# A change to a kernel

A Trainium2 kernel in Tile for eight cores. Each change is traced through the code before it is run; then its result is given, and at the end why.

## The reference

~~~python
import math
import jax, jax.numpy as jnp
from jax import lax
import numpy as np
D_MODEL = 1024
BATCH = 1
SEQ = 1024
DEPTH = 1
CHUNK = 64
Q_BLOCK = 128
SB_HEADS = 8
SB_HEAD_DIM = 64
SB_WIDTH = SB_HEADS * SB_HEAD_DIM
CA_HEADS = 8
CA_HEAD_DIM = 64
CA_WIDTH = CA_HEADS * CA_HEAD_DIM
CA_LEFT_CHUNKS = 8
CA_BAND = (CA_LEFT_CHUNKS + 1) * CHUNK
CA_PAD = CA_LEFT_CHUNKS * CHUNK
REL_CLIP = 128
N_REL = 2 * REL_CLIP + 1
IN_COLS = 3 * SB_WIDTH + 3 * CA_WIDTH + 2 * D_MODEL
PEER_HEADS = 8
PEER_N_KEYS = 128
PEER_N_EXPERTS = PEER_N_KEYS * PEER_N_KEYS
PEER_QUERY_DIM = 256
PEER_HALF = PEER_QUERY_DIM // 2
PEER_TOPK = 16
PEER_TOKEN_BLOCK = 128
RMS_EPS = 1e-6
NEG_INF = -1e30
kernel_name = "hybrid_stickbreak_chunkattn_peer"
def rmsnorm(x, g):
    xf = x.astype(jnp.float32)
    y = xf * lax.rsqrt(jnp.mean(xf * xf, axis=-1, keepdims=True) + RMS_EPS)
    return (y * g.astype(jnp.float32)).astype(x.dtype)
def split_in_proj(p):
    widths = (SB_WIDTH,) * 3 + (CA_WIDTH,) * 3 + (D_MODEL, D_MODEL)
    cuts = np.cumsum(widths)[:-1].tolist()
    return jnp.split(p, cuts, axis=-1)
def stick_breaking_attention(q, k, v):
    B, S, H, Dh = q.shape
    scale = 1.0 / math.sqrt(Dh)
    kf = k.astype(jnp.float32)
    vf = v.astype(jnp.float32)
    key_pos = jnp.arange(S)
    def one_block(i):
        start = i * Q_BLOCK
        qb = lax.dynamic_slice_in_dim(q, start, Q_BLOCK, axis=1).astype(jnp.float32)
        z = jnp.einsum('bqhd,bkhd->bhqk', qb, kf) * scale
        qpos = start + jnp.arange(Q_BLOCK)
        causal = (key_pos[None, :] < qpos[:, None])[None, None]
        log_1m = jnp.where(causal, jax.nn.log_sigmoid(-z), 0.0)
        after = lax.cumsum(log_1m, axis=3, reverse=True) - log_1m
        w = jnp.where(causal, jnp.exp(jax.nn.log_sigmoid(z) + after), 0.0)
        return jnp.einsum('bhqk,bkhd->bqhd', w, vf)
    out = lax.map(one_block, jnp.arange(S // Q_BLOCK))
    return jnp.moveaxis(out, 0, 1).reshape(B, S, H, Dh)
def chunked_rel_attention(q, k, v, rel_table):
    B, S, H, Dh = q.shape
    scale = 1.0 / math.sqrt(Dh)
    kp = jnp.pad(k, ((0, 0), (CA_PAD, 0), (0, 0), (0, 0)))
    vp = jnp.pad(v, ((0, 0), (CA_PAD, 0), (0, 0), (0, 0)))
    rel = jnp.arange(CHUNK)[:, None] + CA_PAD - jnp.arange(CA_BAND)[None, :]
    bias = rel_table.astype(jnp.float32)[:, jnp.clip(rel, -REL_CLIP, REL_CLIP) + REL_CLIP]
    def one_chunk(c):
        start = c * CHUNK
        qc = lax.dynamic_slice_in_dim(q, start, CHUNK, axis=1).astype(jnp.float32)
        kb = lax.dynamic_slice_in_dim(kp, start, CA_BAND, axis=1).astype(jnp.float32)
        vb = lax.dynamic_slice_in_dim(vp, start, CA_BAND, axis=1).astype(jnp.float32)
        s = jnp.einsum('bqhd,bkhd->bhqk', qc, kb) * scale + bias[None]
        valid = (start - CA_PAD + jnp.arange(CA_BAND)) >= 0
        s = jnp.where(valid[None, None, None, :], s, NEG_INF)
        p = jax.nn.softmax(s, axis=-1)
        return jnp.einsum('bhqk,bkhd->bqhd', p, vb)
    out = lax.map(one_chunk, jnp.arange(S // CHUNK))
    return jnp.moveaxis(out, 0, 1).reshape(B, S, H, Dh)
def peer_ffn(h, w_query, sub_keys, expert_u, expert_v):
    B, S, D = h.shape
    tokens = h.reshape(B * S // PEER_TOKEN_BLOCK, PEER_TOKEN_BLOCK, D)
    keys_f = sub_keys.astype(jnp.float32)
    def one_block(xb):
        xf = xb.astype(jnp.float32)
        q = (xb @ w_query).astype(jnp.float32).reshape(PEER_TOKEN_BLOCK, PEER_HEADS, 2, PEER_HALF)
        scores = jnp.einsum('thpc,hpnc->thpn', q, keys_f)
        top_v, top_i = lax.top_k(scores, PEER_TOPK)
        cand_v = (top_v[:, :, 0, :, None] + top_v[:, :, 1, None, :]).reshape(
            PEER_TOKEN_BLOCK, PEER_HEADS, PEER_TOPK * PEER_TOPK)
        cand_i = (top_i[:, :, 0, :, None] * PEER_N_KEYS + top_i[:, :, 1, None, :]).reshape(
            PEER_TOKEN_BLOCK, PEER_HEADS, PEER_TOPK * PEER_TOPK)
        best_v, best_pos = lax.top_k(cand_v, PEER_TOPK)
        expert_idx = jnp.take_along_axis(cand_i, best_pos, axis=-1)
        g = jax.nn.softmax(best_v, axis=-1)
        u = expert_u[expert_idx].astype(jnp.float32)
        a = jax.nn.gelu(jnp.einsum('thkd,td->thk', u, xf), approximate=False)
        vsel = expert_v[expert_idx].astype(jnp.float32)
        return jnp.einsum('thk,thkd->td', g * a, vsel).astype(xb.dtype)
    out = lax.map(one_block, tokens)
    return out.reshape(B, S, D)
def setup_float32(seed: int = 0) -> dict:
    key = jax.random.key(0)
    ks = jax.random.split(key, 16)
    f32 = jnp.float32
    nrm = lambda k, shape, s: jax.random.normal(k, shape, f32) * s
    return {
        "x": nrm(ks[0], (BATCH, SEQ, D_MODEL), 1.0),
        "norm_mix": 1.0 + nrm(ks[1], (DEPTH, D_MODEL), 0.02),
        "w_in": nrm(ks[2], (DEPTH, D_MODEL, IN_COLS), D_MODEL ** -0.5),
        "w_sb_proj": nrm(ks[3], (DEPTH, SB_WIDTH, D_MODEL), SB_WIDTH ** -0.5),
        "w_ca_proj": nrm(ks[4], (DEPTH, CA_WIDTH, D_MODEL), CA_WIDTH ** -0.5),
        "ca_rel_bias": nrm(ks[5], (DEPTH, CA_HEADS, N_REL), 0.5),
        "w_out": nrm(ks[6], (DEPTH, D_MODEL, D_MODEL), D_MODEL ** -0.5),
        "norm_ffn": 1.0 + nrm(ks[7], (DEPTH, D_MODEL), 0.02),
        "peer_w_query": nrm(ks[8], (DEPTH, D_MODEL, PEER_HEADS * PEER_QUERY_DIM), D_MODEL ** -0.5),
        "peer_sub_keys": nrm(ks[9], (DEPTH, PEER_HEADS, 2, PEER_N_KEYS, PEER_HALF), PEER_HALF ** -0.5),
        "peer_u": nrm(ks[10], (DEPTH, PEER_N_EXPERTS, D_MODEL), D_MODEL ** -0.5),
        "peer_v": nrm(ks[11], (DEPTH, PEER_N_EXPERTS, D_MODEL), 0.5),
        "norm_final": 1.0 + nrm(ks[12], (D_MODEL,), 0.02),
    }
def reference_float32(x, norm_mix, w_in, w_sb_proj, w_ca_proj, ca_rel_bias, w_out, norm_ffn,
              peer_w_query, peer_sub_keys, peer_u, peer_v, norm_final):
    B, S, _ = x.shape
    for layer in range(DEPTH):
        h = rmsnorm(x, norm_mix[layer])
        proj = h @ w_in[layer]
        q_sb, k_sb, v_sb, q_ca, k_ca, v_ca, gate_sb, gate_ca = split_in_proj(proj)
        sb4 = lambda t: t.reshape(B, S, SB_HEADS, SB_HEAD_DIM)
        ca4 = lambda t: t.reshape(B, S, CA_HEADS, CA_HEAD_DIM)
        o_sb = stick_breaking_attention(sb4(q_sb), sb4(k_sb), sb4(v_sb)).reshape(B, S, SB_WIDTH)
        o_ca = chunked_rel_attention(ca4(q_ca), ca4(k_ca), ca4(v_ca),
                                     ca_rel_bias[layer]).reshape(B, S, CA_WIDTH)
        br_sb = (o_sb.astype(x.dtype) @ w_sb_proj[layer]).astype(jnp.float32)
        br_ca = (o_ca.astype(x.dtype) @ w_ca_proj[layer]).astype(jnp.float32)
        merged = (jax.nn.sigmoid(gate_sb.astype(jnp.float32)) * br_sb
                  + jax.nn.sigmoid(gate_ca.astype(jnp.float32)) * br_ca)
        x = x + merged.astype(x.dtype) @ w_out[layer]
        h2 = rmsnorm(x, norm_ffn[layer])
        x = x + peer_ffn(h2, peer_w_query[layer], peer_sub_keys[layer],
                         peer_u[layer], peer_v[layer])
    return rmsnorm(x, norm_final)
_drawn_inputs = setup_float32
def setup_float32(seed=0):
    import zlib
    import numpy as np
    out = dict(_drawn_inputs(seed))
    spreads = {}
    factors = {}
    for name, (base, spread) in spreads.items():
        noise = np.random.default_rng([zlib.crc32(name.encode()), seed]).standard_normal(out[name].shape)
        drawn = base * np.exp(spread * noise) if base else spread * noise
        out[name] = __import__('jax').numpy.asarray(drawn.astype(out[name].dtype))
    for name, factor in factors.items():
        out[name] = (out[name] * factor).astype(out[name].dtype)
    return out
def setup_inputs():
    return {k: jnp.asarray(v).astype(jnp.bfloat16) for k, v in setup_float32(0).items()}
def reference(**inputs):
    out = reference_float32(**{k: v.astype(jnp.float32) for k, v in inputs.items()})
    return jax.tree.map(lambda v: v.astype(jnp.bfloat16), out)
~~~

## The kernel

This version passes the check below. Parts that the changes do not touch are left out, as marked.

~~~python
import concourse.bass as bass
from concourse import mybir
P = 128
BF = mybir.dt.bfloat16
F32 = mybir.dt.float32
I32 = mybir.dt.int32
ACT = mybir.ActivationFunctionType
OP = mybir.AluOpType
AX = mybir.AxisListType
GROUPS = [list(range(8))]
EPS = 1e-6
NEG = -1e30
RECTS = [(0, 1, 16), (1, 1, 8), (2, 2, 5), (4, 4, 3), (8, 8, 1)]
NCAND = sum(na * nb for _, na, nb in RECTS)
def input_shard_spec():
    ax = ("core_a", "core_b", "hbm")
    return {
        "peer_u": (None, ax, None),
        "peer_v": (None, ax, None),
        "ca_rel_bias": (None, ax, None),
    }
def kernel(tc, ins, outs):
    nc = tc.nc
    with tc.sbuf_pool(name="sb", bufs=1) as sb, tc.psum_pool(name="ps", bufs=1) as ps, tc.tile_pool(
        name="dr", bufs=1, space=bass.MemoryType.DRAM
    ) as dr:
        _body(tc, nc, sb, ps, dr, ins, outs)
class Arena:
    def __init__(self, pool):
        self.pool, self.top = pool, 0
    def take(self, nbytes):
        off = self.top
        self.top += (nbytes + 31) // 32 * 32
        return off
def _body(tc, nc, sb, ps, dr, ins, outs):
    V, S, T, G = nc.vector, nc.scalar, nc.tensor, nc.gpsimd
    arena = Arena(sb)
    def at(off, shape, dt, name):
        return sb.tile(shape, dt, name=name, offset=off)
    def new(shape, dt, name):
        n = 1
        for s in shape[1:]:
            n *= s
        return at(arena.take(n * mybir.dt.size(dt)), shape, dt, name)
    def bank(name, shape=None, dt=F32):
        return ps.tile(shape or [P, 512], dt, name=name, tag="bank", bufs=8)
    def sm(name, shape, dt):
        return bank(name, shape, dt)
    HF = [slice(0, 512), slice(512, 1024)]
    PE_, ACT_, DVE_ = mybir.EngineType.PE, mybir.EngineType.Activation, mybir.EngineType.DVE
    K = 1024
    A32 = arena.take(32 * K)
    B32 = arena.take(32 * K)
    C32 = arena.take(32 * K)
    D32 = arena.take(32 * K)
    E18 = arena.take(18 * K)
    F8 = arena.take(8 * K)
    H8 = arena.take(8 * K)
    R24 = arena.take(24 * K)
    epst = new([P, 2], F32, "epst")
    G.memset(epst[:], EPS)
    def sqrt_table():
        S.activation(out=epst[:, 1:2], in_=epst[:, 0:1], func=ACT.Sqrt)
    X4 = arena.take(4 * K)
    wz = at(X4 + 2 * K, [P, 512], BF, "wz")
    V.memset(wz[:], 0.0)
    def warm(n):
        pw = bank("warm")
        for _ in range(n):
            T.matmul(pw[:], lhsT=wz[:, 0:P], rhs=wz[:], start=True, stop=True)
    warm(6)
    sqrt_table()
    def const(name, base, pattern, cm, op, fill, init):
        t = new([P, P], BF, name)
        G.memset(t[:], init)
        G.affine_select(out=t[:], in_=t[:], pattern=pattern, compare_op=op, fill=fill, base=base, channel_multiplier=cm)
        return t
    ident = const("ident", 0, [[-1, P]], 1, OP.is_equal, 0.0, 1.0)
    flip = const("flip", -127, [[1, P]], 1, OP.is_equal, 0.0, 1.0)
    ntri = const("ntri", 0, [[-1, P]], 1, OP.is_ge, 0.0, -1.0)
    nones = new([P, P], BF, "nones")
    G.memset(nones[:], -1.0)
    iota_c = new([P, P, 4], BF, "iota_c")
    G.iota(iota_c[:], pattern=[[1, P], [0, 4]], base=0, channel_multiplier=0, allow_small_or_imprecise_dtypes=True)
    iota_n = new([P, P], I32, "iota_n")
    G.iota(iota_n[:], pattern=[[1, P]], base=0, channel_multiplier=0)
    iota_a = new([P, 16, 16], BF, "iota_a")
    G.iota(iota_a[:], pattern=[[1, 16], [0, 16]], base=0, channel_multiplier=0, allow_small_or_imprecise_dtypes=True)
    posc = new([P, NCAND], I32, "posc")
    off = 0
    for a0, na, nb in RECTS:
        G.iota(posc[:, off : off + na * nb], pattern=[[16, na], [1, nb]], base=a0 * 16, channel_multiplier=0)
        off += na * nb
    selz = new([P, 240], BF, "selz")
    G.memset(selz[:], 0.0)
    x = ins["x"]
    xs = at(A32, [P, 8, 1024], BF, "xs")
    xown = new([P, 1024], BF, "xown")
    w_in = ins["w_in"][0].rearrange("(k p) c -> p k c", p=P)
    wqkv = at(R24, [P, 8, 384], BF, "wqkv")
    wg = at(R24 + 6 * K, [P, 8, 256], BF, "wg")
    ed = dr.tile([1, 512], BF, name="ed")
    biasE = at(R24 + 16 * K, [P, 384], BF, "biasE")
# ... lines 104 to 112 left out
    for n in range(1, 4, 2):
        nc.sync.dma_start(out=xs[:, n, :], in_=x[0, n * P : (n + 1) * P, :])
    gain8 = new([16, P], BF, "gain8")
    nc.scalar.dma_start(out=gain8[0:8], in_=ins["norm_mix"][0].rearrange("(k p) -> k p", p=P))
    nc.scalar.dma_start(out=gain8[8:16], in_=ins["norm_ffn"][0].rearrange("(k p) -> k p", p=P))
# ... lines 118 to 122 left out
    for b in range(2):
        nc.sync.dma_start(
            out=wg[:, :, b * 128 : b * 128 + 128], in_=w_in[:, :, bass.ds(pid * 128 + 3072 + b * 1024, 128)]
        )
    src = bass.AP(tensor=ed.tensor, offset=ed.offset + 1, ap=[[1, P], [1, 384]])
# ... lines 128 to 130 left out
    for i in range(16):
        m = i if i < 12 else 17 - i
        off = F8 + m * 2 * K if m < 4 else B32 + 16 * K + (m - 4) * 2 * K
        un.append(at(off, [P, 1024], BF, "un"))
    def un_load(i):
        nc.sync.dma_start(out=un[i][:], in_=ins["peer_u"][0, i * P : (i + 1) * P, :])
    for i in range(8):
        un_load(i)
    wproj = at(C32, [P, 8, 1024], BF, "wproj")
    nc.sync.dma_start(out=wproj[0:64], in_=ins["w_sb_proj"][0].rearrange("(s d) n -> d s n", d=64))
    nc.sync.dma_start(out=wproj[64:128], in_=ins["w_ca_proj"][0].rearrange("(s d) n -> d s n", d=64))
    wout = at(C32 + 16 * K, [P, 8, 1024], BF, "wout")
    nc.sync.dma_start(out=wout[:], in_=ins["w_out"][0].rearrange("(k p) c -> p k c", p=P))
    for i in range(8, 12):
        un_load(i)
    keys = at(B32 + 8 * K, [P, 16, P], BF, "keys")
    nc.sync.dma_start(out=keys[:], in_=ins["peer_sub_keys"][0].rearrange("h p n c -> n (h p) c"))
    gmixf = new([P, 8], F32, "gmixf")
    gffnf = new([P, 8], F32, "gffnf")
    ssq = new([P, 12], F32, "ssq")
    rstd = new([P, 12], F32, "rstd")
    def sumsq(on_act, src_, col, rows=slice(0, P)):
        n = src_.shape[-1]
        junk = at(H8 + (4 if on_act else 6) * K, [P, 1024], BF, "junk")
        if on_act:
            S.activation(out=junk[rows, 0:n], in_=src_, func=ACT.Square, accum_out=ssq[rows, col : col + 1])
        else:
            V.tensor_tensor_reduce(
                out=junk[rows, 0:n], in0=src_, in1=src_, scale=1.0, scalar=0.0, op0=OP.mult, op1=OP.add,
                accum_out=ssq[rows, col : col + 1],
            )
    def rs(col, rows=slice(0, P)):
        r = rstd[rows, col : col + 1]
        S.activation(out=r, in_=ssq[rows, col : col + 1], func=ACT.Sqrt, scale=1.0 / 1024, bias=epst[rows, 0:1])
        V.reciprocal(r, r)
        return r
    hT = at(A32 + 16 * K, [P, 8, 1024], BF, "hT")
    qz = at(R24 + 10 * K, [P, 1024], BF, "qz")
    qc = at(X4, [P, 1024], BF, "qc")
    V.memset(qz[64:128], 0.0)
    V.memset(qc[0:64], 0.0)
    kT = at(R24 + 12 * K, [P, 1024], BF, "kT")
    vv = at(R24 + 14 * K, [P, 8, P], BF, "vv")
    def cp(on_act, out, in_):
        if on_act:
            S.activation(out=out, in_=in_, func=ACT.Copy)
        else:
            V.tensor_copy(out, in_)
    def fold(lo, hi, on_act=(2, 5, 7)):
        for k in range(8):
            if k in on_act:
                S.activation(out=wqkv[:, k, lo:hi], in_=wqkv[:, k, lo:hi], func=ACT.Copy, scale=gmixf[:, k : k + 1])
            else:
                V.tensor_scalar(wqkv[:, k, lo:hi], wqkv[:, k, lo:hi], gmixf[:, k : k + 1], None, OP.mult)
    def foldg():
        for k in range(8):
            if k in (2, 5, 7):
                S.activation(out=wg[:, k, :], in_=wg[:, k, :], func=ACT.Copy, scale=gmixf[:, k : k + 1])
            else:
                V.tensor_scalar(wg[:, k, :], wg[:, k, :], gmixf[:, k : k + 1], None, OP.mult)
    def qk(hf, blk, mid=None):
        pq = bank("pq")
        for k in range(8):
            if k == 4 and mid:
                mid()
            T.matmul(pq[:], lhsT=wqkv[:, k, blk * P : (blk + 1) * P], rhs=hT[:, k, HF[hf]], start=k == 0, stop=k == 7)
        return pq
    rbs = at(E18 + 9 * K, [P, 1024], F32, "rbs")
    rhl = new([P, 8], BF, "rhl")
    def scales(hf):
        c = slice(hf * 4, hf * 4 + 4)
        S.activation(out=rstd[:, c], in_=ssq[:, c], func=ACT.Sqrt, scale=1.0 / 1024, bias=epst[:, 0:1])
        V.reciprocal(rstd[:, c], rstd[:, c])
        V.tensor_copy(rhl[:, c], rstd[:, c])
        dg = at(E18 + (13 + hf) * K, [P, 4, P], BF, "dg")
        G.tensor_tensor(
            dg[:], ident[:].unsqueeze(1).to_broadcast([P, 4, P]), rhl[:, c].unsqueeze(2).to_broadcast([P, 4, P]), OP.mult
        )
        return dg
    def spread(hf, dg):
        rb = bank("rb", [P, 4, P])
        T.matmul(rb[:], lhsT=nones[:], rhs=dg[:], start=True, stop=True)
        S.activation(out=rbs[:, HF[hf]], in_=rb[:].rearrange("p n t -> p (n t)"), func=ACT.Copy)
    def qk_out(hf, blk, pq):
        for dst, r in ((kT, slice(0, P)),) if blk else ((qz, slice(0, 64)), (qc, slice(64, P))):
            V.scalar_tensor_tensor(dst[r, HF[hf]], pq[r], (-0.125, -1.0)[blk], rbs[r, HF[hf]], OP.mult, OP.mult)
    def vmm(hf, pv=None, ns=range(4)):
        pv = pv or bank("pv", [P, 4, P])
        for n in ns:
            for k in range(8):
                T.matmul(
                    pv[:, n, :], lhsT=hT[:, k, (hf * 4 + n) * P : (hf * 4 + n + 1) * P], rhs=wqkv[:, k, 256:384], start=k == 0, stop=k == 7
                )
        return pv
    def v_out(hf, pv):
        for n in range(4):
            m = hf * 4 + n
            if True:
                S.activation(out=vv[:, m, :], in_=pv[:, n, :], func=ACT.Copy, scale=rstd[:, m : m + 1])
    def xt(n):
        tp = bank("tp", [P, 8, P], BF)
        for k in range(8):
            T.transpose(tp[:, k, :], xs[:, n, k * P : (k + 1) * P], ident[:])
        return tp
    def xt_out(n, on_act, tp):
        cp(on_act, hT[:, :, n * P : (n + 1) * P], tp[:])
    def ss(n, on_act):
        sumsq(on_act, xs[:, n, :], n)
    keysT = new([P, 16, P], BF, "keysT")
    def keys_mm(i):
        tp = sm("tpk", [P, 8, P], BF)
        for k in range(8):
            T.transpose(tp[:, k, :], keys[:, i * 8 + k, :], ident[:])
        return tp
    UT = [at(D32 + i * 16 * K, [P, 8, 1024], BF, "UT") for i in range(2)]
    def u_mm(i):
        tp = sm("tpu", [P, 8, P], BF)
        for k in range(8):
            T.transpose(tp[:, k, :], un[i][:, k * P : (k + 1) * P], ident[:])
        return tp
    def u_out(i, on_act, tp):
        cp(on_act, UT[i // 8][:, :, (i % 8) * P : (i % 8 + 1) * P], tp[:])
    def u_transpose(i, on_act):
        u_out(i, on_act, u_mm(i))
    sp = at(E18, [P, 36 * P], BF, "sp")
    wst = at(E18 + 9 * K, [P, 36 * P], BF, "wst")
    sps = at(D32 + 16 * K, [P, 28 * P], BF, "sps")
    offs = [sum((8 - j) * P for j in range(kb)) for kb in range(8)]
    offr = [o - 8 * P for o in offs]
    def zmm(z, kb, h, stop, r=slice(0, P)):
        w = min(512, 1024 - kb * P - h * 512)
        c = kb * P + h * 512
        T.matmul(z[:, 0:w], lhsT=kT[r, kb * P : (kb + 1) * P], rhs=qz[r, c : c + w], start=True, stop=stop, skip_group_check=True)
        return w
    def causal(t, o):
        G.affine_select(
            out=t[:, o : o + P], in_=t[:, o : o + P], pattern=[[1, P]], compare_op=OP.is_gt, fill=0.0, base=0, channel_multiplier=-1
        )
    def halves(kb):
        return range(2 if kb < 4 else 1)
    graw = at(B32, [P, 3, 256], F32, "graw")
    rstdh = new([P, 5], F32, "rstdh")
    def bias_flip():
        pb = bank("pb", [P, 3, P])
        for b in range(3):
            T.matmul(pb[:, 2 - b, :], lhsT=biasE[:, b * P : (b + 1) * P], rhs=flip[:], start=True, stop=True)
        V.tensor_copy(biasq[:, 256:640], pb[:].rearrange("p b k -> p (b k)"))
        V.tensor_copy(biasq[:, 0:256].rearrange("p (b k) -> p b k", b=2), pb[:, 0:1, :].to_broadcast([P, 2, P]))
        V.memset(biasq[0:64, 576:640], NEG)
        V.memset(biasq[64:128, 0:64], NEG)
    def gate_mm(j):
        pg = bank("pg")
        for k in range(8):
            T.matmul(pg[:, 0:256], lhsT=hT[:, k, j * P : (j + 1) * P], rhs=wg[:, k, :], start=k == 0, stop=k == 7)
        return pg
    gs_ = at(B32 + 12 * K, [P, 8, 256], BF, "gsend")
    SIG = arena.take(4 * K)
    sig = at(SIG, [P, 8, 2, P], BF, "sig")
    def gate_send():
        with tc.collective(replica_groups=GROUPS, shared_outs=[sig[:]], sems=1) as cc:
            (rcv,) = cc.sems
            inc = cc.remote_dma_broadcast_einops(
                sig[:].rearrange("p r g c -> p r (g c)"), gs_[:], remote_sem=rcv, rearrange="R p S t -> S p R t"
            )
            cc.wait_inc(rcv, inc, acquire=[sig[:]])
    stat = new([P, 5, 8], F32, "stat")
    O = at(R24 + 20 * K, [P, 1024], BF, "O")
    d0 = D32 + 23 * K
    soff = [d0, d0 + 2560, B32 + 4 * K, R24, d0 + 5120, d0 + 7168, B32 + 4 * K + 2560, d0 + 8704]
    sf = [at(soff[j], [P, (min(7 - j, 4) + 1) * P], F32, "sf") for j in range(8)]
    pr = [at(H8 + (j % 3) * 1280, [P, 640], BF, "pr") for j in range(8)]
    prT = [at(H8 + 3840 + (j % 3) * 1280, [P, 5, P], BF, "prT") for j in range(8)]
    s4 = None
    def nblk(j):
        return min(7 - j, 4) + 1
    def ca_far():
        nonlocal s4
        s4 = bank("s4", [P, 4, P])
        for i in range(4):
            m = 7 - i
            T.matmul(s4[:, i, :], lhsT=qc[64:128, m * P : (m + 1) * P], rhs=kT[64:128, m * P : (m + 1) * P], start=True, stop=True)
    def ca_scores(j):
        n = 7 - j
        nb = nblk(j)
        w = min(nb, 4) * P
        c = (n - nb + 1) * P
        s = bank("s")
        T.matmul(s[:, 0:w], lhsT=qc[64:128, n * P : (n + 1) * P], rhs=kT[64:128, c : c + w], start=True, stop=True)
        return s
    def ca_max(j, s):
# ... lines 321 to 326 left out
        if nb == 5:
            V.tensor_tensor_reduce(
                out=sf[j][:, 512:640], in0=s4[:, j, :], in1=biasq[:, 512:640], scale=1.0, scalar=init, op0=OP.add, op1=OP.max, accum_out=m5
            )
            init = m5
        V.tensor_tensor_reduce(
            out=sf[j][:, 0:w], in0=s[:, 0:w], in1=biasq[:, b0 : b0 + w], scale=1.0, scalar=init, op0=OP.add, op1=OP.max, accum_out=m
        )
        V.tensor_scalar(nm, m, -1.0, None, OP.mult)
    def ca_exp(j):
        n = 7 - j
        S.activation(
            out=pr[j][:, 0 : nblk(j) * P], in_=sf[j][:, 0 : nblk(j) * P], func=ACT.Exp, bias=stat[:, 1, n : n + 1], accum_out=stat[:, 2, n : n + 1]
        )
    def ca_scale(j):
        n = 7 - j
        w = nblk(j) * P
        V.reciprocal(stat[:, 3, n : n + 1], stat[:, 2, n : n + 1])
        V.tensor_scalar(pr[j][:, 0:w], pr[j][:, 0:w], stat[:, 3, n : n + 1], None, OP.mult)
    def ca_transposes(j):
        pt = bank("pt", [P, 5, P], BF)
        for b in range(nblk(j)):
            T.transpose(pt[:, b, :], pr[j][:, b * P : (b + 1) * P], ident[:])
        return pt
    def ca_out(j):
        n = 7 - j
        nb = nblk(j)
        for b in range(nb):
            T.matmul(
                po[n // 4][64:128, n % 4 * P : (n % 4 + 1) * P],
                lhsT=vv[:, n - nb + 1 + b, 64:128],
                rhs=prT[j][:, b, :],
                start=b == 0,
                stop=b == nb - 1,
                skip_group_check=True,
            )
    def sb_logw(kb):
        o = offs[kb]
        zs = []
        for h in halves(kb):
            z = bank("zb")
            w = zmm(z, kb, h, False)
            lo = o + h * 512
            T.matmul(z[:, 0:w], lhsT=ntri[:], rhs=sp[:, lo : lo + w], start=False, stop=kb == 7, skip_group_check=True)
            if kb < 7:
                s0 = P if h == 0 else 0
                ro = offr[kb + 1] - P + h * 512
                T.matmul(z[:, s0:w], lhsT=nones[:], rhs=sps[:, ro + s0 : ro + w], start=False, stop=True, skip_group_check=True)
            zs.append((z, lo, w))
        return zs
    def sb_exp(zs):
        for z, lo, w in zs:
            S.activation(out=wst[:, lo : lo + w], in_=z[:, 0:w], func=ACT.Exp)
            if lo in offs:
                causal(wst, lo)
# ... lines 382 to 395 left out
    def sp_sums(kb):
        if kb:
            o, ro, w = offs[kb], offr[kb], 1024 - kb * P
            G.tensor_copy(sps[:, ro : ro + P], sp[:, o : o + P])
            if kb < 7:
                G.tensor_tensor(sps[:, ro + P : ro + w], sp[:, o + P : o + w], sps[:, offr[kb + 1] : offr[kb + 1] + w - P], OP.add)
    def pair(j):
        kb = 7 - j
        zs, sc = [], {}
        for h in halves(kb):
            z = bank("z")
            zs.append((z, zmm(z, kb, h, True, slice(0, 64))))
            if h == 0:
                if j == 0:
                    ca_far()
                else:
                    sc[j - 1] = ca_scores(j - 1)
            elif j == 7:
                sc[7] = ca_scores(7)
        return zs, sc
    def sp_act(kb, zs):
        for h, (z, n) in enumerate(zs):
            lo = offs[kb] + h * 512
            S.activation(out=sp[:, lo : lo + n], in_=z[:, 0:n], func=ACT.Softplus)
            if h == 0:
                causal(sp, lo)
    with tc.manual_schedule(engines={PE_, ACT_, DVE_}):
        t = {n: xt(n) for n in (1, 0)}
        t[3] = xt(3)
        tpw = bank("tpw", [P, 16], BF)
        T.transpose(tpw[:], gain8[:], ident[0:16, 0:16])
        t[2] = xt(2)
        ss(1, True)
# ... lines 429 to 432 left out
        xt_out(3, True, t[3])
        xt_out(2, False, t[2])
        fold(0, 128, (4, 7))
        q0 = qk(0, 0)
        V.tensor_copy(gffnf[:], tpw[:, 8:16])
        fold(128, 256, (4, 6, 7))
        ss(2, True)
        k0 = qk(0, 1)
        ss(3, False)
        fold(256, 384)
        dg0 = scales(0)
        t = [xt(n) for n in range(4, 8)]
        v0 = vmm(0)
        ss(4, True)
        ss(6, False)
        xt_out(4, False, t[0])
        ss(5, True)
        xt_out(5, False, t[1])
        xt_out(6, True, t[2])
        ss(7, True)
        xt_out(7, False, t[3])
        dg1 = scales(1)
        spread(0, dg0)
        q1 = qk(1, 0)
        qk_out(0, 0, q0)
        qk_out(0, 1, k0)
        S.activation(out=epst[:, 1:2], in_=epst[:, 0:1], func=ACT.Softplus)
        V.tensor_scalar(rstdh[:], rstd[:, 3:8], 0.5, None, OP.mult)
        k1 = qk(1, 1, lambda: spread(1, dg1))
        foldg()
        v_out(0, v0)
        qk_out(1, 0, q1)
        qk_out(1, 1, k1)
        bias_flip()
        v1 = vmm(1)
        late_gate = None
        def gate_raw():
            nonlocal late_gate
            if late_gate:
                g, pg = late_gate
                S.activation(out=graw[:, g, :], in_=pg[:, 0:256], func=ACT.Copy, scale=rstd[:, g : g + 1])
                late_gate = None
        ahead = [pair(0), pair(1)]
        for j in range(8):
            kb = 7 - j
            zs, sc_ = ahead.pop(0)
            sp_act(kb, zs)
            if j < 7:
                gate_raw()
            if j == 1:
                v_out(1, v1)
            sp_sums(kb)
            if 1 <= j < 7:
                ahead.append(pair(j + 1))
            g = {1: 0, 2: 1, 4: 2}.get(j)
            if g is not None:
                pg = gate_mm(g)
            elif j == 3:
                tu = u_mm(0)
            for i in sc_:
                ca_max(i, sc_[i])
            if g is not None:
                late_gate = (g, pg)
            elif j == 3:
                u_out(0, False, tu)
        po = [bank("po") for _ in range(2)]
        ca_exp(0)
        gate_raw()
        ca_scale(0)
        order = [6, 5, 4, 3, 2, 1, 0, 7]
        pgs = {}
        for j, kb in enumerate(order):
            if j < 7:
                ca_exp(j + 1)
            zs = sb_logw(kb)
            if j == 0:
                pgs = {i: gate_mm(i) for i in (3, 4, 5)}
            if j in (1, 2):
                pgs[j + 5] = gate_mm(j + 5)
            if j == 0:
                tu = u_mm(1)
            pt = ca_transposes(j)
            sb_exp(zs)
            V.tensor_copy(prT[j][:, 0 : nblk(j), :], pt[:, 0 : nblk(j), :])
            if j < 7:
                ca_scale(j + 1)
            if j == 0:
                u_out(1, False, tu)
            if j == 3:
                S.activation(out=gs_[:, 0:3, :], in_=graw[:], func=ACT.Tanh, scale=0.5)
            if j < 5:
                S.activation(out=gs_[:, j + 3, :], in_=pgs.pop(j + 3)[:, 0:256], func=ACT.Tanh, scale=rstdh[:, j : j + 1])
            if j == 4:
                gate_send()
            if j:
                ca_out(j - 1)
                sb_out(order[j - 1])
        ca_out(7)
        V.tensor_copy(O[:, 0:512], po[0][:])
        sb_out(7)
        S.activation(out=O[:, 512:1024], in_=po[1][:], func=ACT.Copy)
        sqrt_table()
    wq = [at(A32 + i * 16 * K, [P, 8, 1024], BF, "wq") for i in range(2)]
    wqd = ins["peer_w_query"][0].rearrange("(k p) c -> p k c", p=P)
    nc.sync.dma_start(out=wq[0][:], in_=wqd[:, :, 0:1024])
    Or = at(R24 + 22 * K, [P, 8, P], BF, "Or")
    with tc.collective(replica_groups=GROUPS, shared_outs=[Or[:]], sems=1) as cc:
        (rcv,) = cc.sems
        inc = cc.remote_dma_broadcast_einops(
            Or[:], O[:].rearrange("p (s t) -> p s t", s=8), remote_sem=rcv, rearrange="R p S t -> S p R t"
        )
        cc.wait_inc(rcv, inc, acquire=[Or[:]])
    for i in range(2, 7):
        u_transpose(i, i % 2 == 1)
    mg = [at(R24 + (4 + 2 * i) * K, [P, 1024], BF, "mg") for i in range(2)]
    mT = at(R24 + 8 * K, [P, 8, P], BF, "mT")
    py = [bank("py") for _ in range(2)]
    x2 = at(X4, [P, 1024], F32, "x2")
    hx = at(R24 + 18 * K, [P, 1024], BF, "hx2")
    h2o = at(R24 + 22 * K, [P, 8, P], BF, "h2o")
    msq = new([P, 1], F32, "msq")
    def first_half(rows=slice(0, P)):
        V.tensor_scalar(msq[rows], ssq[rows, 8:9], 1.0 / 1024, EPS, OP.mult, OP.add)
    def total_rs(rows=slice(0, P), col=9):
        r = rstd[rows, 10:11]
        S.activation(out=r, in_=ssq[rows, col : col + 1], func=ACT.Sqrt, scale=1.0 / 1024, bias=msq[rows])
        V.reciprocal(r, r)
        return r
    for i in range(12, 16):
        un_load(i)
    with tc.manual_schedule(engines={PE_, ACT_, DVE_}):
        br = []
        for hf in range(2):
            br.append([bank("brs"), bank("brc")])
            for s in range(8):
                for i in range(2):
                    T.matmul(
                        br[hf][i][:],
                        lhsT=Or[i * 64 : (i + 1) * 64, s, :],
                        rhs=wproj[i * 64 : (i + 1) * 64, s, HF[hf]],
                        start=s == 0,
                        stop=s == 7,
                    )
        def merge(hf):
            sl = HF[hf]
            for i in range(2):
                V.scalar_tensor_tensor(
                    mg[i][:, sl].rearrange("p (r c) -> p r c", c=P), sig[:, hf * 4 : hf * 4 + 4, i, :], 1.0,
                    br[hf][i][:].rearrange("p (r c) -> p r c", c=P), OP.add, OP.mult,
                )
            V.tensor_tensor(mg[0][:, sl], mg[0][:, sl], mg[1][:, sl], OP.add)
            tpm = bank("tpm", [P, 4, P], BF)
            for k in range(4):
                T.transpose(tpm[:, k, :], mg[0][:, (hf * 4 + k) * P : (hf * 4 + k + 1) * P], ident[:])
            S.activation(out=mT[:, hf * 4 : hf * 4 + 4, :], in_=tpm[:], func=ACT.Copy)
        def project(h, k0):
            for k in range(k0, k0 + 4):
                T.matmul(py[h][:], lhsT=mT[:, k, :], rhs=wout[:, k, HF[h]], start=k == 0, stop=k == 7)
        merge(0)
        u_transpose(7, True)
        nc.scalar.dma_start(out=wq[1][:], in_=wqd[:, :, 1024:2048])
        tu = u_mm(12)
        project(0, 0)
        merge(1)
        u_out(12, True, tu)
        project(1, 0)
        project(0, 4)
        project(1, 4)
        for hf in range(2):
            V.scalar_tensor_tensor(x2[:, HF[hf]], py[hf][:], 0.5, xown[:, HF[hf]], OP.mult, OP.add)
            sumsq(True, x2[:, HF[hf]], 8 + hf)
        first_half()
        u_transpose(8, False)
        r = total_rs()
        V.tensor_scalar(hx[:, HF[0]], x2[:, HF[0]], r, None, OP.mult)
        S.activation(out=hx[:, HF[1]], in_=x2[:, HF[1]], func=ACT.Copy, scale=r)
        um = [u_mm(9), u_mm(10)]
        km = [keys_mm(i) for i in range(2)]
        tp2 = []
        for k0, k1 in ((0, 4), (4, 6), (6, 8)):
            tp = bank("tp2", [P, k1 - k0, P], BF)
            for k in range(k0, k1):
                T.transpose(tp[:, k - k0, :], hx[:, k * P : (k + 1) * P], ident[:])
            if k1 < 8:
                V.tensor_tensor(h2o[:, k0:k1, :], tp[:], gffnf[:, k0:k1].unsqueeze(2).to_broadcast([P, k1 - k0, P]), OP.mult)
            else:
                for k in range(k0, k1):
                    S.activation(out=h2o[:, k, :], in_=tp[:, k - k0, :], func=ACT.Copy, scale=gffnf[:, k : k + 1])
        um.append(u_mm(11))
        for i in range(2):
            V.tensor_copy(keysT[:, i * 8 : i * 8 + 8, :], km[i][:])
        for i in range(3):
            u_out(9 + i, i != 1, um[i])
    x27 = at(SIG, [16, 1024], F32, "x27")
    nc.sync.dma_start(out=x27[:], in_=x2[112:128])
    h2 = at(E18, [P, 8, 1024], BF, "h2")
    with tc.collective(replica_groups=GROUPS, shared_outs=[h2[:]], sems=1) as cc:
        (rcv,) = cc.sems
        inc = cc.remote_dma_broadcast_einops(
            h2[:], h2o[:].rearrange("p k t -> p (k t)"), remote_sem=rcv, repeat="R p f -> S p R f"
        )
        cc.wait_inc(rcv, inc, acquire=[h2[:]])
    h2v = h2[:].rearrange("p r (k t) -> p r k t", k=8)
    sc = at(R24 + 8 * K, [P, 16, P], F32, "sc")
    def q_part(i):
        pq = bank("pqq", [P, 4, P])
        for h in range(4):
            for k in range(8):
                c = (i % 2 * 4 + h) * P
                T.matmul(pq[:, h, :], lhsT=wq[i // 2][:, k, c : c + P], rhs=h2o[:, k, :], start=k == 0, stop=k == 7)
        qh = at(R24 + i * K, [P, 4, P], BF, "qh")
        ql = at(R24 + 4 * K + i * K, [P, 4, P], BF, "ql")
        S.activation(out=qh[:], in_=pq[:], func=ACT.Copy)
        V.tensor_tensor(ql[:], pq[:], qh[:], OP.subtract)
        return qh, ql
    def score_part(i, q):
        psc = bank("psc", [P, 4, P])
        for h in range(4):
            for x_ in range(2):
# ... lines 652 to 659 left out
        )
    q_ = None
    for i in range(5):
        nq = q_part(i) if i < 4 else None
        if 1 <= i < 4:
            u_transpose(12 + i, True)
        if q_ is not None:
            score_part(i - 1, q_)
        q_ = nq
    av = at(B32, [P, 16, 1024], BF, "av")
    def u_block(i, hfs=(0, 1)):
        for hf in hfs:
            pu = bank("pu")
            for k in range(8):
                T.matmul(
                    pu[:],
                    lhsT=UT[i // 8][:, k, (i % 8) * P : (i % 8 + 1) * P],
                    rhs=h2v[:, hf * 4 : hf * 4 + 4, k, :],
                    start=k == 0,
                    stop=k == 7,
                )
            S.activation(out=av[:, i, HF[hf]], in_=pu[:], func=ACT.Gelu)
    top = new([P, 16, 16], F32, "top")
    for hp in range(16):
        tmp = at(R24 + (hp % 2) * 512, [P, P], F32, "tmpk")
# ... lines 685 to 688 left out
    tid2 = at(R24 + 20 * K, [P, 256, 2], BF, "tid2")
    V.tensor_scalar(tidx[:], top[:].bitcast(I32), 127, None, OP.bitwise_and)
    V.tensor_copy(tid2[:], tidx[:].rearrange("p h a -> p (h a)").unsqueeze(2).to_broadcast([P, 256, 2]))
    topv = top[:].rearrange("p (h s) a -> p h s a", s=2)
    cand = at(R24 + 1 * K, [P, 8, NCAND], F32, "cand")
    off = 0
    for a0, na, nb in RECTS:
        V.tensor_tensor(
            cand[:, :, off : off + na * nb].rearrange("p h (a b) -> p h a b", a=na),
            topv[:, :, 0, a0 : a0 + na].unsqueeze(3).to_broadcast([P, 8, na, nb]),
            topv[:, :, 1, 0:nb].unsqueeze(2).to_broadcast([P, 8, na, nb]),
            OP.add,
        )
        off += na * nb
    V.scalar_tensor_tensor(
        cand[:].bitcast(I32), cand[:].bitcast(I32), -256, posc[:].unsqueeze(1).to_broadcast([P, 8, NCAND]), OP.bitwise_and, OP.bitwise_or
    )
    best = new([P, 8, 16], F32, "best")
    for h in range(8):
        tmp = at(R24 + 3 * K + (h % 2) * 256, [P, NCAND], F32, "tmpc")
# ... lines 709 to 713 left out
    V.tensor_scalar(abi[:, :, 0, :], best[:].bitcast(I32), 240, 4, OP.bitwise_and, OP.logical_shift_right)
    V.tensor_scalar(abi[:, :, 1, :], best[:].bitcast(I32), 15, None, OP.bitwise_and)
    V.tensor_copy(abb[:], abi[:].rearrange("p h s k -> p (h s) k"))
    eq = at(R24 + 7 * K, [P, 16, 16, 16], BF, "eq")
# ... lines 718 to 720 left out
    eq2 = eq[:].rearrange("p h a (m z) -> p (h a) m z", z=2)
    V.tensor_tensor(eq2, eq2, tid2[:].unsqueeze(2).to_broadcast([P, 256, 8, 2]), OP.mult)
    for w in (8, 4, 2, 1):
        V.tensor_tensor(eq[:, :, 0:w, :], eq[:, :, 0:w, :], eq[:, :, w : 2 * w, :], OP.add)
    ge = at(R24 + 4 * K, [P, 8, 16], F32, "ge")
    gs = at(R24 + 4 * K + 512, [P, 8], F32, "gs")
    ijg = at(R24 + 15 * K, [P, 3, 8, 16], BF, "ijg")
    V.tensor_copy(ijg[:, 0:2].rearrange("p s h k -> p h s k"), eq[:, :, 0, :].rearrange("p (h s) k -> p h s k", s=2))
    V.tensor_tensor(ge[:], best[:], best[:, :, 0:1].to_broadcast([P, 8, 16]), OP.subtract)
    T3 = new([P, 3, P], BF, "T3")
    def router_end():
        S.activation(out=ge[:], in_=ge[:], func=ACT.Exp)
        V.tensor_reduce(out=gs[:], in_=ge[:], axis=AX.X, op=OP.add)
        V.reciprocal(gs[:], gs[:])
        V.tensor_tensor(ijg[:, 2], ge[:], gs[:].unsqueeze(2).to_broadcast([P, 8, 16]), OP.mult)
        tp = sm("tpg", [P, 3, P], BF)
        for i in range(3):
            T.transpose(tp[:, i, :], ijg[:, i].rearrange("p h k -> p (h k)"), ident[:])
        V.tensor_copy(T3[:], tp[:])
# ... lines 740 to 742 left out
    def w_onehots(q):
        base = H8 if q % 2 == 0 else R24 + 16 * K
        EJ = at(base, [P, 4, P, 4], BF, "EJ")
        EI = at(base + 4 * K, [P, 4, P, 4], BF, "EI")
        def tok(i):
            return T3[:, i, q * 16 : q * 16 + 16].rearrange("p (g t) -> p g t", g=4).unsqueeze(2).to_broadcast([P, 4, P, 4])
        V.tensor_tensor(EJ[:], tok(1), ic, OP.is_equal)
        V.tensor_tensor(EI[:], tok(0), ic, OP.is_equal)
        V.tensor_tensor(EI[:], EI[:], tok(2), OP.mult)
        return EJ, EI
    def w_build(q, E):
        EJ, EI = E
# ... lines 755 to 761 left out
        if s == 1:
            with tc.collective(replica_groups=GROUPS, shared_outs=[Wr[c][:]], sems=1) as cc:
# ... lines 764 to 769 left out
                )
                cc.wait_inc(rcv, inc, acquire=[Wr[c][:]])
    Vt = at(A32, [P, 16, 1024], BF, "Vt")
    vd = ins["peer_v"][0].rearrange("(i p) d -> p i d", p=P)
# ... lines 774 to 779 left out
    E = w_onehots(0)
    u_block(5, (1,))
    for i in range(6, 16):
        u_block(i)
        if 6 <= i < 14:
            w_build(i - 6, E)
            if i < 13:
                E = w_onehots(i - 5)
# ... lines 788 to 797 left out
    HQ = [slice(0, 512), slice(512, 896), slice(896, 1024)]
    A, Pre, acc = {}, {}, {}
    def pieces(q):
        return HQ if q == 7 else HF
    def weigh(q):
        c, s = q // 2, q % 2
        A[q] = at(D32 + (q % 4) * 4 * K, [P, 16, 8, 16], BF, "A")
        for lo, hi in ((0, 8), (8, 14), (14, 16)) if q == 0 else ((0, 16),):
            V.tensor_tensor(
                A[q][:, lo:hi].rearrange("p i r t -> p r i t"),
                Wr[c][:, :, lo:hi, s * 16 : s * 16 + 16],
                av[:, lo:hi].rearrange("p i (r t) -> p r i t", r=8)[:, :, :, q * 16 : q * 16 + 16],
                OP.mult,
            )
    def partial(q, h, mid=None):
        sl = pieces(q)[h]
        w = sl.stop - sl.start
        pp = bank("pp", [P, w])
        for i in range(16):
            if i == 8 and mid:
                mid()
            T.matmul(pp[:], lhsT=A[q][:, i].rearrange("p r t -> p (r t)"), rhs=Vt[:, i, sl], start=i == 0, stop=i == 15)
        Pse = at(R24 + q % 2 * 2 * K + sl.start * 2, [P, w], BF, "Pse")
        S.activation(out=Pse[:], in_=pp[:], func=ACT.Copy)
        return Pse
    def spread_out(cc, k, dst, src, **kw):
        inc = cc.remote_dma_broadcast_einops(dst, src, remote_sem=cc.sems[k], **kw)
        cc.wait_inc(cc.sems[k], inc, acquire=[dst])
    def pre_tile(q, h):
        sl = pieces(q)[h]
        Pre[q, h] = at(H8 + (q - 6) * 2 * K + sl.start * 2, [P, sl.stop - sl.start], BF, "Pre")
        return Pre[q, h]
    def send_pre(cc, k, q, h, Pse):
        spread_out(cc, k, Pre[q, h][:], Pse[:], rearrange="R (S t) d -> S (R t) d", sizes={"t": 16})
    def reduce_piece(q, h):
        sl = pieces(q)[h]
        row = q % 7 * 16
        acc[q, h] = bank("acc", [P, sl.stop - sl.start])
        T.matmul(acc[q, h][:], lhsT=selz[:, 112 - row : 240 - row], rhs=Pre[q, h][:], start=True, stop=True)
    def add_parts(rows, hf):
        sl = HF[hf]
        V.tensor_reduce(out=xg[rows, sl], in_=part[rows, :, sl].rearrange("p r d -> p d r"), axis=AX.X, op=OP.add)
        V.tensor_tensor(x2[rows, sl], x2[rows, sl], xg[rows, sl], OP.add)
    def squares(rows, g=None):
        for hf in range(2):
            sl = HF[hf]
            if g:
                V.tensor_tensor(x2[rows, sl], x2[rows, sl], acc[g, hf][rows], OP.add)
            sumsq(True, x2[rows, sl], 8 + hf, rows)
            V.tensor_tensor(xg[rows, sl], x2[rows, sl], gfin[rows, sl], OP.mult)
            if hf == 0:
                first_half(rows)
    def scale(rows):
        r = total_rs(rows)
        V.tensor_scalar(fin[rows], xg[rows], r, None, OP.mult)
    def residual7(h):
        sl = HQ[h]
        V.tensor_tensor(x27[:, sl], x27[:, sl], acc[7, h][0:16], OP.add)
        sumsq(True, x27[:, sl], 8 + h, slice(0, 16))
    def gain7(h):
        V.tensor_tensor(xg7[:, HQ[h]], x27[:, HQ[h]], gfin[0:16, HQ[h]], OP.mult)
    def mean7():
        V.scalar_tensor_tensor(msq[0:16], ssq[0:16, 9:10], 1.0 / 1024, msq[0:16], OP.mult, OP.add)
    def scale7():
        r = total_rs(slice(0, 16), 10)
        V.scalar_tensor_tensor(fin7[:, 0:512], x27[:, 0:512], r, gfin[0:16, 0:512], OP.mult, OP.mult)
        S.activation(out=fin7[:, 512:1024], in_=xg7[:, 512:1024], func=ACT.Copy, scale=r)
    def gather(cc, k, rows):
        spread_out(cc, k, fall[rows], fin[rows], repeat="R p f -> S p R f")
        nc.sync.dma_start(out=ov[rows], in_=fall[rows])
    G1, G2, G3 = slice(0, 64), slice(64, 96), slice(96, 112)
    S.activation(out=epst[:, 1:2], in_=av[:, 15, 1023:1024], func=ACT.Sqrt, scale=0.0, bias=epst[:, 0:1])
# ... lines 870 to 931 left out
~~~

## The check

Each version is built for the chip and then run in the instruction-level simulator with its race detector on. The run must end, and the outputs must be finite and agree with the reference within bounds. A version can fail by a data race, a semaphore race, a deadlock, NaN or inf, wrong values, a read of memory that it has not written, or a refusal by the build. The simulator fills memory that was never written with NaN and refuses most reads of bytes that still belong to an earlier tile. Tile gives a tile its slot at its first write; tiles of one tag take their slots in the order in which the code first writes them, while other ready work may be reordered; a deadlock over slots is found when the kernel is built.

## Change 1, to the kernel above

~~~diff
--- before.py
+++ after.py
@@ -195,7 +195,8 @@
                 mid()
             T.matmul(pq[:], lhsT=wqkv[:, k, blk * P : (blk + 1) * P], rhs=hT[:, k, HF[hf]], start=k == 0, stop=k == 7)
         return pq
-    rbs = at(E18 + 9 * K, [P, 1024], F32, "rbs")
+    SIG = arena.take(4 * K)
+    rbs = at(SIG, [P, 1024], F32, "rbs")
     rhl = new([P, 8], BF, "rhl")
     def scales(hf):
         c = slice(hf * 4, hf * 4 + 4)
@@ -269,7 +270,6 @@
     def halves(kb):
         return range(2 if kb < 4 else 1)
     graw = at(B32, [P, 3, 256], F32, "graw")
-    rstdh = new([P, 5], F32, "rstdh")
     def bias_flip():
         pb = bank("pb", [P, 3, P])
         for b in range(3):
@@ -278,19 +278,24 @@
         V.tensor_copy(biasq[:, 0:256].rearrange("p (b k) -> p b k", b=2), pb[:, 0:1, :].to_broadcast([P, 2, P]))
         V.memset(biasq[0:64, 576:640], NEG)
         V.memset(biasq[64:128, 0:64], NEG)
-    def gate_mm(j):
+    def gate_mm(u):
+        i, c = u % 2, u // 2 * 256
         pg = bank("pg")
         for k in range(8):
-            T.matmul(pg[:, 0:256], lhsT=hT[:, k, j * P : (j + 1) * P], rhs=wg[:, k, :], start=k == 0, stop=k == 7)
+            T.matmul(pg[:, 0:256], lhsT=wg[:, k, i * P : (i + 1) * P], rhs=hT[:, k, c : c + 256], start=k == 0, stop=k == 7)
         return pg
-    gs_ = at(B32 + 12 * K, [P, 8, 256], BF, "gsend")
-    SIG = arena.take(4 * K)
+    def gate_scale(u, out, pg):
+        V.tensor_tensor(out, pg[:, 0:256], rbs[:, u // 2 * 256 : u // 2 * 256 + 256], OP.mult)
+    def gate_tanh(u, in_):
+        q = u // 2 * 2
+        S.activation(out=gs_[:, q : q + 2, u % 2, :], in_=in_.rearrange("p (s t) -> p s t", s=2), func=ACT.Tanh, scale=-0.5)
+    gs_ = at(B32 + 12 * K, [P, 8, 2, P], BF, "gsend")
     sig = at(SIG, [P, 8, 2, P], BF, "sig")
     def gate_send():
         with tc.collective(replica_groups=GROUPS, shared_outs=[sig[:]], sems=1) as cc:
             (rcv,) = cc.sems
             inc = cc.remote_dma_broadcast_einops(
-                sig[:].rearrange("p r g c -> p r (g c)"), gs_[:], remote_sem=rcv, rearrange="R p S t -> S p R t"
+                sig[:].rearrange("p r g t -> p r (g t)"), gs_[:].rearrange("p s g t -> p s (g t)"), remote_sem=rcv, rearrange="R p S t -> S p R t"
             )
             cc.wait_inc(rcv, inc, acquire=[sig[:]])
     stat = new([P, 5, 8], F32, "stat")
@@ -457,7 +462,6 @@
         qk_out(0, 0, q0)
         qk_out(0, 1, k0)
         S.activation(out=epst[:, 1:2], in_=epst[:, 0:1], func=ACT.Softplus)
-        V.tensor_scalar(rstdh[:], rstd[:, 3:8], 0.5, None, OP.mult)
         k1 = qk(1, 1, lambda: spread(1, dg1))
         foldg()
         v_out(0, v0)
@@ -470,7 +474,7 @@
             nonlocal late_gate
             if late_gate:
                 g, pg = late_gate
-                S.activation(out=graw[:, g, :], in_=pg[:, 0:256], func=ACT.Copy, scale=rstd[:, g : g + 1])
+                gate_scale(g, graw[:, g, :], pg)
                 late_gate = None
         ahead = [pair(0), pair(1)]
         for j in range(8):
@@ -505,8 +509,12 @@
             if j < 7:
                 ca_exp(j + 1)
             zs = sb_logw(kb)
+            if j in (2, 3):
+                gate_scale(j + 4, pgs[j + 4][:, 0:256], pgs[j + 4])
             if j == 0:
                 pgs = {i: gate_mm(i) for i in (3, 4, 5)}
+                for u in pgs:
+                    gate_scale(u, pgs[u][:, 0:256], pgs[u])
             if j in (1, 2):
                 pgs[j + 5] = gate_mm(j + 5)
             if j == 0:
@@ -519,9 +527,10 @@
             if j == 0:
                 u_out(1, False, tu)
             if j == 3:
-                S.activation(out=gs_[:, 0:3, :], in_=graw[:], func=ACT.Tanh, scale=0.5)
+                for u in range(3):
+                    gate_tanh(u, graw[:, u, :])
             if j < 5:
-                S.activation(out=gs_[:, j + 3, :], in_=pgs.pop(j + 3)[:, 0:256], func=ACT.Tanh, scale=rstdh[:, j : j + 1])
+                gate_tanh(j + 3, pgs.pop(j + 3)[:, 0:256])
             if j == 4:
                 gate_send()
             if j:
@@ -544,7 +553,7 @@
         cc.wait_inc(rcv, inc, acquire=[Or[:]])
     for i in range(2, 7):
         u_transpose(i, i % 2 == 1)
-    mg = [at(R24 + (4 + 2 * i) * K, [P, 1024], BF, "mg") for i in range(2)]
+    mg = [at(R24 + (4 + 2 * i) * K, [P, 8, P], BF, "mg") for i in range(2)]
     mT = at(R24 + 8 * K, [P, 8, P], BF, "mT")
     py = [bank("py") for _ in range(2)]
     x2 = at(X4, [P, 1024], F32, "x2")
@@ -564,27 +573,25 @@
         br = []
         for hf in range(2):
             br.append([bank("brs"), bank("brc")])
-            for s in range(8):
-                for i in range(2):
-                    T.matmul(
-                        br[hf][i][:],
-                        lhsT=Or[i * 64 : (i + 1) * 64, s, :],
-                        rhs=wproj[i * 64 : (i + 1) * 64, s, HF[hf]],
-                        start=s == 0,
-                        stop=s == 7,
-                    )
+            for r in range(4):
+                c = (hf * 4 + r) * P
+                for s in range(8):
+                    for i in range(2):
+                        T.matmul(
+                            br[hf][i][:, r * P : (r + 1) * P],
+                            lhsT=wproj[i * 64 : (i + 1) * 64, s, c : c + P],
+                            rhs=Or[i * 64 : (i + 1) * 64, s, :],
+                            start=s == 0,
+                            stop=s == 7,
+                        )
         def merge(hf):
-            sl = HF[hf]
             for i in range(2):
                 V.scalar_tensor_tensor(
-                    mg[i][:, sl].rearrange("p (r c) -> p r c", c=P), sig[:, hf * 4 : hf * 4 + 4, i, :], 1.0,
-                    br[hf][i][:].rearrange("p (r c) -> p r c", c=P), OP.add, OP.mult,
+                    mg[i][:, hf * 4 : hf * 4 + 4, :], sig[:, hf * 4 : hf * 4 + 4, i, :], 1.0,
+                    br[hf][i][:].rearrange("p (r t) -> p r t", t=P), OP.add, OP.mult,
                 )
-            V.tensor_tensor(mg[0][:, sl], mg[0][:, sl], mg[1][:, sl], OP.add)
-            tpm = bank("tpm", [P, 4, P], BF)
-            for k in range(4):
-                T.transpose(tpm[:, k, :], mg[0][:, (hf * 4 + k) * P : (hf * 4 + k + 1) * P], ident[:])
-            S.activation(out=mT[:, hf * 4 : hf * 4 + 4, :], in_=tpm[:], func=ACT.Copy)
+            sl = slice(hf * 4, hf * 4 + 4)
+            V.tensor_tensor(mT[:, sl, :], mg[0][:, sl, :], mg[1][:, sl, :], OP.add)
         def project(h, k0):
             for k in range(k0, k0 + 4):
                 T.matmul(py[h][:], lhsT=mT[:, k, :], rhs=wout[:, k, HF[h]], start=k == 0, stop=k == 7)
@@ -594,8 +601,8 @@
         tu = u_mm(12)
         project(0, 0)
         merge(1)
+        project(1, 0)
         u_out(12, True, tu)
-        project(1, 0)
         project(0, 4)
         project(1, 4)
         for hf in range(2):
~~~

### Trace

1. Hunks in order.
 - `SIG = arena.take(4 * K)` moves up; `rbs` moves from E18+9K to SIG (4 KiB).
 - `rstdh` is removed.
 - `gate_mm(u)` swaps operands: weights stationary, 256 tokens moving, bank tag unchanged.
 - `gate_scale` (DVE) and `gate_tanh` (ACT) are new.
 - `gs_` becomes [P,8,2,P]; the send uses `(g t)` views.
 - `gate_raw` calls `gate_scale`.
 - The second loop gains DVE scales at j = 0, 2, 3.
 - Tanh calls become `gate_tanh`.
 - `mg` becomes [P,8,P].
 - The branch matmuls swap operands, looping over r inside each bank.
 - `merge` writes `mT` directly; the `tpm` transposes and ACT copy go.
 - `project(1, 0)` moves before `u_out(12, True, tu)`.

2. Space and names. SIG is taken once, only earlier; `rstdh` frees 32 bytes. `rbs` is 1024 × 4 = 4096 bytes and `sig` is 8 × 2 × 128 × 2 = 4096, so each fills the region exactly. Both printed uses of `rstdh` leave with its definition. `gate_tanh` names `gs_`, bound below it but before any call. Closed.

3. What is in `rbs`? `spread` multiplies `nones` (−1) by `dg` (identity times `rhl`), so every partition of column n·128+t holds −rstd of that token, rounded to bf16. Half 0 is written by `spread(0, dg0)`, half 1 by the `mid` inside `k1`; both precede `ahead = [pair(0), pair(1)]` in trace order. Unit 0 reads columns 0:256, unit 3 reads 256:512, unit 7 reads 768:1024. All 1024 are written under the name `rbs` before the first `gate_scale`. The sign is negative, and `gate_tanh` uses `scale=-0.5`, giving tanh(0.5·rstd·gate). The extra bf16 rounding of rstd is of the order of 0.2 to 0.4 percent on the gate argument, which is then stored in bf16 after tanh anyway. Closed.

4. Gate indices. Unit u has i = u % 2 and c = u // 2 · 256.
 - u = 0: gate 0, tokens 0:256.
 - u = 3: gate 1, tokens 256:512.
 - u = 7: gate 1, tokens 768:1024.

 The stationary operand is [128 rows, 128 columns] and the moving one [128, 256], so the output is [gate column, token], 256 fp32 columns, within one bank. `gate_tanh` writes `gs_[:, q : q + 2, u % 2, :]` with q = 0, 2, 6 for those units. The eight units cover four block pairs times two gates, so all of `gs_` is written. Shapes [P,2,128] agree on both sides.

5. Are the new operands legal? `gate_scale` has one PSUM input, one SBUF input, and an fp32 output to PSUM or `graw`. The PSUM page of the Trainium skill allows VectorE one PSUM tensor input and 4-byte writes. In place, each output element depends only on the same input element. Legal.

6. Order of the second loop.
 - j=0: gate_mm 3, 4, 5, then three scales, then tanh(3).
 - j=1: gate_mm 6; tanh(4).
 - j=2: `gate_scale(6, …)` finds `pgs[6]` from j=1; then gate_mm 7; tanh(5).
 - j=3: `gate_scale(7, …)` finds `pgs[7]` from j=2; tanh(0..2) from `graw`, tanh(6).
 - j=4: tanh(7), then `gate_send()`.

 `graw` gets units 0, 1, 2 from j = 1, 2, 4 of the first loop, each scaled in the next iteration (j = 2, 3, 5). Every read follows its write, and Tile derives the PE→DVE→ACT waits, also keeping engines apart by bank.

7. Could bank slots deadlock? `pgs` tiles are first written and last read at the same places in the code as before; only a DVE access sits between. At j=0 the live banks are one `zb` (kb=6), three `pg`, one `tpu`, one `pt`: six. At j=1: one `zb`, units 4, 5, 6, one `pt`, one `po` at the first output matmuls (`sb_out` partly unseen): at most six. At j=2, `zb` for kb=4 is one, with units 5, 6, 7, `pt` and one `po`: six. At j=3 kb=3 has two halves, with units 6 and 7, `pt`, one `po`: six. Each DVE scale waits only on PE work earlier in program order, and each tanh on an earlier scale. No cycle.

8. Can a peer's broadcast into `sig` overwrite `rbs` while it is still read here? This is the serious question, since SIG was fresh memory before. The last `rbs` read is `gate_scale(7)` at j=3; `gate_send` comes at j=4. `sig` is created earlier but gets its slot only at its first write, the collective, so earlier `rbs` reads are not reads of a superseded tile. Tile's release of `rbs` depends on all its accessors, and `sig` cannot take the bytes before it. For remote cores, `shared_outs=[sig[:]]` declares the destination, and a Tile collective has ready signals its peers wait for; a core does not signal for a destination it does not yet own. So a fast peer is held until this core's DVE has finished with `rbs`. No semaphore was added or shared: `sems=1` and its `wait_inc` are unchanged. Closed by the release plus the ready signals.

9. With `rbs` out of E18+9K, `wst` no longer waits on it. `dg` at E18+13K and +14K still precedes `wst` and is released by `spread`. The late gate reads do not overlap `wst` in address, which the j=0 `sb_exp` starts to fill. Closed.

10. Send layout. Source [p, S, (g t)] on core R goes to core S as [p, R, (g t)]. `sig[p, r, g, t]` is therefore column p of block r, gate g, own token t. `wg` is loaded at `pid * 128 + 3072 + b * 1024`, so block r is indeed columns r·128 onward.

11. Branch matmuls. For hf=0, r=0: c=0, out[col, token] = Σ over s and d of `wproj[d, s, col]`·`Or[d, s, token]`, the transpose of the former product. Middle: hf=0, r=3, c=384. Last: hf=1, r=3, c=896, output columns 384:512. Does `start` at r=1 harm r=0 in the same bank? It clears the bank's bits, not data, and r=0 has already had its s=7 matmul; nothing accumulates there later. The interleaved i=0 and i=1 use separate banks `brs` and `brc`, so the skill's warning about row tiles sharing a PSUM bank is met: each row tile has its own bank. Operands share partitions i·64. Closed.

12. Merge. hf=0, i=1: `sig[:, 0:4, 1, :]` is [P,4,128]; `br` viewed `(r t)` is [P,4,128]; both are [column, block, token]. (tanh+1)·branch summed gives `mT[col, k, token]`, the layout `project` takes as `lhsT` against `wout[:, k, …]`. The 0.5 in `x2` completes the sigmoid. hf=1 fills k=4..7 before `project(0, 4)`. `mT` (R24+8K) does not meet `mg` (R24+4K to 8K).

13. Moved `project(1, 0)`: it reads `mT` 0..3, written by `merge(0)`. The bank for `py[1]` is taken with `tu` and `py[0]` live and `br` released by the merges: well under eight. `u_out(12)` still follows `u_mm(12)`. Removing `tpm` removes a bank and its waits together.

14. Weighing. No fault is found; transposition, sign, destination and token mapping all agree. The riskiest access is the remote write of `sig` over `rbs`, closed by `shared_outs=[sig[:]]` with `gate_send()` placed after the last scale. The remaining doubt is the unseen builder detail there and the rounded rstd. The forecast is a pass.

Verdict before the run: it passes the check (chance of passing: 87 in 100).

### Result

The version passed the check.

## Why change 1 passed

A near version gave wrong values:

~~~text
AssertionError: relative error 5.132085e-01 > 2e-2
assert 0.5132085018740743 < 0.02
~~~

From that version to this one (the hunks that bear on the fault; 8 others are left out):

~~~diff
--- before.py
+++ after.py
@@ -279,11 +279,16 @@
         V.memset(biasq[0:64, 576:640], NEG)
         V.memset(biasq[64:128, 0:64], NEG)
-    def gate_mm(j):
+    def gate_mm(u):
+        i, c = u % 2, u // 2 * 256
         pg = bank("pg")
         for k in range(8):
-            T.matmul(pg[:, 0:256], lhsT=hT[:, k, j * P : (j + 1) * P], rhs=wg[:, k, :], start=k == 0, stop=k == 7)
+            T.matmul(pg[:, 0:256], lhsT=wg[:, k, i * P : (i + 1) * P], rhs=hT[:, k, c : c + 256], start=k == 0, stop=k == 7)
         return pg
-    gs_ = at(B32 + 12 * K, [P, 8, 256], BF, "gsend")
-    SIG = arena.take(4 * K)
+    def gate_scale(u, out, pg):
+        V.tensor_tensor(out, pg[:, 0:256], rbs[:, u // 2 * 256 : u // 2 * 256 + 256], OP.mult)
+    def gate_tanh(u, in_):
+        q = u // 2 * 2
+        S.activation(out=gs_[:, q : q + 2, u % 2, :], in_=in_.rearrange("p (s t) -> p s t", s=2), func=ACT.Tanh, scale=-0.5)
+    gs_ = at(B32 + 12 * K, [P, 8, 2, P], BF, "gsend")
     sig = at(SIG, [P, 8, 2, P], BF, "sig")
     def gate_send():
@@ -520,7 +528,8 @@
                 u_out(1, False, tu)
             if j == 3:
-                S.activation(out=gs_[:, 0:3, :], in_=graw[:], func=ACT.Tanh, scale=0.5)
+                for u in range(3):
+                    gate_tanh(u, graw[:, u, :])
             if j < 5:
-                S.activation(out=gs_[:, j + 3, :], in_=pgs.pop(j + 3)[:, 0:256], func=ACT.Tanh, scale=rstdh[:, j : j + 1])
+                gate_tanh(j + 3, pgs.pop(j + 3)[:, 0:256])
             if j == 4:
                 gate_send()
@@ -566,25 +575,22 @@
             br.append([bank("brs"), bank("brc")])
             for r in range(4):
-              for s in range(8):
-                for i in range(2):
-                    T.matmul(
-                        br[hf][i][:, r * P : (r + 1) * P],
-                        lhsT=wproj[i * 64 : (i + 1) * 64, s, (hf * 4 + r) * P : (hf * 4 + r + 1) * P],
-                        rhs=Or[i * 64 : (i + 1) * 64, s, :],
-                        start=s == 0,
-                        stop=s == 7,
-                    )
+                c = (hf * 4 + r) * P
+                for s in range(8):
+                    for i in range(2):
+                        T.matmul(
+                            br[hf][i][:, r * P : (r + 1) * P],
+                            lhsT=wproj[i * 64 : (i + 1) * 64, s, c : c + P],
+                            rhs=Or[i * 64 : (i + 1) * 64, s, :],
+                            start=s == 0,
+                            stop=s == 7,
+                        )
         def merge(hf):
-            sl = HF[hf]
             for i in range(2):
                 V.scalar_tensor_tensor(
-                    mg[i][:, sl].rearrange("p (r c) -> p r c", c=P), sig[:, hf * 4 : hf * 4 + 4, i, :], 1.0,
-                    br[hf][i][:].rearrange("p (r c) -> p r c", c=P), OP.add, OP.mult,
+                    mg[i][:, hf * 4 : hf * 4 + 4, :], sig[:, hf * 4 : hf * 4 + 4, i, :], 1.0,
+                    br[hf][i][:].rearrange("p (r t) -> p r t", t=P), OP.add, OP.mult,
                 )
-            V.tensor_tensor(mg[0][:, sl], mg[0][:, sl], mg[1][:, sl], OP.add)
-            tpm = bank("tpm", [P, 4, P], BF)
-            for k in range(4):
-                T.transpose(tpm[:, k, :], mg[0][:, (hf * 4 + k) * P : (hf * 4 + k + 1) * P], ident[:])
-            S.activation(out=mT[:, hf * 4 : hf * 4 + 4, :], in_=tpm[:], func=ACT.Copy)
+            sl = slice(hf * 4, hf * 4 + 4)
+            V.tensor_tensor(mT[:, sl, :], mg[0][:, sl, :], mg[1][:, sl, :], OP.add)
         def project(h, k0):
             for k in range(k0, k0 + 4):
~~~

The place most open to error is the meaning of the two 128-long axes. Once `lhsT` is `wproj` and `rhs` is `Or`, the code's matmul rule (`lhsT.T @ rhs`, the Trainium skill's TensorE page) gives a bank of [column, token]. The gate must then be column-major, and no transpose may follow.

The passing version meets both. `gate_mm` has `lhsT=wg[:, k, i * P : (i + 1) * P]`, so gate columns lie on partitions. `gate_tanh` stores [column, block, gate, token]. `V.tensor_tensor(mT[:, sl, :], ...)` writes the sum straight into `project`'s `lhsT` layout.

The near version had swapped the branch operands but kept `lhsT=hT[...]` in `gate_mm`, so `sig` was token-major. The gate of token a, column b scaled the branch value of column a, token b. It also kept `T.transpose(tpm[:, k, :], ...)`, which turned `mT` back to token-major, so `project` contracted over tokens. All sizes are 128 and everything is written, so nothing is refused or NaN, and the message is only `relative error 5.132085e-01 > 2e-2`. Which of the two mismatches contributes how much was not run. The deciding rule comes from the code and that skill page.

The run, with its race detector on, also found no fault in the reuse of the `rbs` bytes: the last `gate_scale` is at j=3, the send at j=4, and `shared_outs=[sig[:]]` declares the destination. The place of this core's own send does not by itself hold a peer's write; what holds it is not printed.

The trace in hindsight. The forecast was right. Steps 4, 10, 11 and 12 decided it: gate, branch and `mT` all have columns on partitions, and `merge` no longer transposes. The recount agrees: units 0 to 7 fill four block pairs times two gates, `rbs` and `sig` are 4096 bytes each, and the second loop holds at most six of eight banks at j = 1, 2 and 3. Step 7 leaned on `sb_out`, which is partly unseen. Step 8 leaned on how peers are held until the destination is free, which the printed code does not show. The simulator's pass settles both doubts there and the rounded rstd within the bound; it settles nothing about the chip.

To carry over. When a matmul's stationary and moving operands are swapped, write the meaning of each axis beside every elementwise partner, later transpose and following `lhsT`; with 128 tokens and 128 columns the shapes agree even when the layouts do not.
